# A change to a kernel

A Trainium2 kernel in raw Bass. Each change is traced through the code before it is run; then its result is given, and at the end why.

## The inputs

From the reference program:

~~~python
D_MODEL = 1024
BATCH = 1
SEQ = 256
DEPTH = 2
CONV_DIM = 512
CONV_WIDTH = 3
NSA_HEADS = 8
NSA_GROUPS = 2
HEADS_PER_GROUP = NSA_HEADS // NSA_GROUPS
HEAD_DIM = 64
ROT_DIM = HEAD_DIM // 4
ROPE_THETA = 500000.0
CMP_BLOCK = 32
CMP_STRIDE = 16
CMP_HIDDEN = 256
SLC_BLOCK = 64
N_SELECT = 16
WINDOW = 512
MEM_LEN = 256
MEM_HEADS = 4
MEM_HEAD_DIM = 128
D_FF = 2816
Q_BLOCK = 128
EPS = 1e-6
NEG = -1e30
BIG = 1e30
SPLIT_SIZES = (CONV_DIM, CONV_DIM, CONV_DIM, NSA_HEADS * HEAD_DIM, 6 * NSA_GROUPS * HEAD_DIM, 3 * NSA_HEADS, MEM_HEADS * MEM_HEAD_DIM, 3 * D_MODEL)
MIX_IN = 3 * CONV_DIM + NSA_HEADS * HEAD_DIM + 6 * NSA_GROUPS * HEAD_DIM + 3 * NSA_HEADS + MEM_HEADS * MEM_HEAD_DIM + 3 * D_MODEL
RMS_EPS = 1e-6
SSD_HEAD_DIM = 64
SSD_D_INNER = D_MODEL
SSD_HEADS = SSD_D_INNER // SSD_HEAD_DIM
SSD_GROUPS = 4
SSD_D_STATE = 128
SSD_CONV = 4
SSD_CHUNK = 256
SSD_CONV_DIM = SSD_D_INNER + 2 * SSD_GROUPS * SSD_D_STATE
DIL_HEAD_DIM = 64
DIL_HEADS_PER_GROUP = 8
def setup_inputs(seed=0):
    out = dict(first_inputs(seed))
    for name, value in second_inputs(seed + 1).items():
        if name != "x":
            out[name + "_2"] = value
    return out
def setup_inputs(seed=0):
    import zlib
    import numpy as np
    out = dict(_drawn_inputs(seed))
    spreads = {}
    factors = {'mem_norm': 6.194,
     'cmp_pos_k': 8.0,
     'cmp_k_b1': 31.362,
     'cmp_v_b1': 8.0,
     'even_conv_b_2': 8.0,
     'even_ssd_norm_w_2': 2.826,
     'even_q_norm_2': 8.0,
     'even_k_norm_2': 8.0,
     'odd_norm_w_2': 8.0,
     'odd_q_norm_2': 8.0,
     'odd_k_norm_2': 8.0}
    for name, (base, spread) in spreads.items():
        noise = np.random.default_rng([zlib.crc32(name.encode()), seed]).standard_normal(out[name].shape)
        drawn = base * np.exp(spread * noise) if base else spread * noise
        out[name] = jnp.asarray(drawn.astype(out[name].dtype))
    for name, factor in factors.items():
        out[name] = (out[name] * factor).astype(out[name].dtype)
    return out
~~~

## The kernel

This version passes the check below. Parts that the changes do not touch are left out, as marked.

~~~python
from contextlib import ExitStack
import concourse.bass as bass
import numpy as np
from concourse import mybir
F32 = mybir.dt.float32
F32R = mybir.dt.float32r
I32 = mybir.dt.int32
ALU = mybir.AluOpType
ACT = mybir.ActivationFunctionType
AX = mybir.AxisListType
P = 128
SEQ, NT = 256, 2
D, KD = 1024, 8
# ... lines 14 to 18 left out
NHEAD = 8
NCMP = SEQ // 16 - 1
ROT = 8
THETA = 500000.0
MAGIC = 1.5 * 2.0**23
SSD_H, DIL_H, MOBA_H = 16, 24, 16
EPS = 1e-6
NEG = -1e30
SCALE = HD**-0.5
# ... lines 28 to 34 stand in the diff
FFN_CHUNKS, A_CHUNKS, B_CHUNKS, A_LAST_CHUNKS, C_CHUNKS, D_CHUNKS = FT, 7, 1, 1, 2, 3
GATE_CHUNKS, EMPTY_CHUNKS, BRANCH_CHUNKS, OUT_CHUNKS = 8, 2, 4, 3
AT_KEYS = 0
AT_FFN1 = 1
AT_C = AT_FFN1 + FFN_CHUNKS
AT_A = AT_C + C_CHUNKS
# ... lines 41 to 44 left out
AT_EMPTY = AT_GATE + GATE_CHUNKS
AT_BRANCH = AT_EMPTY + EMPTY_CHUNKS
AT_OUT = AT_BRANCH + BRANCH_CHUNKS
# ... lines 48 to 62 left out
U_BRANCH, U_FFN2 = 3 * AT_BRANCH, 3 * AT_FFN2
U_EVEN, U_OB, U_OA = (3 * at for at in (AT_EA, AT_OB, AT_OA))
U_OUT, U_EO, U_OO = (3 * at for at in (AT_OUT, AT_EO, AT_OO))
N_OUT, N_EO, N_OO = KD, 12, 8
N_BRANCH = 12
# ... lines 68 to 71 left out
CMP_PLACES = [("gate", 0), ("gate", 1), ("gate", 2), ("cmp", 0)] + [("ring", n) for n in range(4)]
GATE_UNITS = [*range(U_GATE, U_GATE + N_GATE)]
BRANCH_UNITS = [*range(U_BRANCH, U_BRANCH + N_BRANCH)]
OUT_UNITS = [*range(U_OUT, U_OUT + N_OUT)]
# ... lines 76 to 78 left out
LAYER_SPLIT = [*range(U_FFN1, U_FFN1 + N_FFN), *MEMORY_UNITS, *AB_UNITS, *CMP_UNITS, *GATE_UNITS, *BRANCH_UNITS, *OUT_UNITS,
# ... lines 80 to 94 left out
EVEN_AT = {name: n for n, name in enumerate(EVEN_ORDER)}
# ... lines 96 to 104 left out
PLACES = 4
def place(u):
    if u in CMP_UNITS:
        return CMP_PLACES[u - CMP_UNITS[0]]
    for kind, first, n in (("gate", U_GATE, N_GATE), ("branch", U_BRANCH, N_BRANCH)):
        if first <= u < first + n:
            return kind, (u - first) % PLACES
# ... lines 112 to 120 left out
def held_before(u):
    kind, at = place(u)
    if u in CMP_UNITS:
        return U_FFN1 + N_FFN - 1
    if kind == "out":
        return GATE_UNITS[-1] if at < 3 else BRANCH_UNITS[-1]
    if kind == "held":
        return OUT_UNITS[-1]
# ... lines 129 to 133 left out
def occupants(units, used, before):
    turn = {u: n for n, u in enumerate(used)}
    last = {place(u): n - len(before) for n, u in enumerate(before) if place(u)[0] == "ring"}
    free_at = []
    for u in units:
# ... lines 139 to 141 left out
        free_at.append(max(last[place(u)] + 1, 1 - HIGHS))
# ... lines 143 to 152 left out
    + [("qm", 0), ("kc", 0), ("vc", 0)] + [("qm", h) for h in range(1, 4)]
)
ROPED = [("q", a) for a in range(4)] + [("kslc", 0), ("kwin", 0)]
MIX_UNITS = [("mem", h, 0) for h in range(4)] + [("nsa", a, branch) for a in range(4) for branch in range(2)]
EVEN_UNITS = [("dil", h, 0) for h in range(8)]
ODD_UNITS = [("moba", p, 0) for p in range(MOBA_H // 2)]
# ... lines 159 to 165 stand in the diff
def output_of(units, s):
    return s - units[s][2]
def gates_at(s):
    first = EARLY_GATES + 2 * min(s, 8) + max(min(s, len(MIX_UNITS)) - 8, 0)
    return range(first, first + (2 if s < 8 else 1 if s < len(MIX_UNITS) else 0))
class Jobs:
    def __init__(self):
        self.turn = dict.fromkeys(BANKS, 0)
        self.count = [0] * 8
        self.number = {}
    def add(self, ring, *name):
        at = FIRST_BANK[ring] + self.turn[ring] % BANKS[ring]
        self.turn[ring] += 1
        self.put(at, *name)
    def put(self, bank, *name):
        self.number[name] = (bank, self.count[bank])
        self.count[bank] += 1
# ... lines 183 to 189 left out
    def attention(self, tag, units):
        lag, outputs = LAG[tag], 0
        for s in range(len(units) + lag + 1):
# ... lines 193 to 195 left out
            if tag == "mix":
                for n in gates_at(s):
                    self.put(6 + n % 2, "gate", *divmod(n, 3))
# ... lines 199 to 201 left out
            if s > lag and units[s - lag - 1][2] == 0:
                if tag == "mix":
                    self.put(4 + outputs % 2, "PV", tag, s - lag - 1)
# ... lines 205 to 207 left out
    def ffn(self, f):
# ... lines 209 to 211 left out
        for t in range(FT):
            self.add("G", "ff", f, t)
            if t >= (NT if f else 0):
                self.put(2 + t % 2, "fu", f, t)
        self.four(("ffn_out", f))
def layer_jobs():
# ... lines 218 to 225 left out
    for n, (kind, at) in enumerate(MIX_TILES):
        if n < 3 * CF:
            j.put(n % 4, kind, at)
        else:
            j.add("G", kind, at)
    for kind, at in ROPED:
        j.add("T", "rot", kind, at)
    for i in range(NT):
        j.add("Y", "tok", i)
    for c in range(2):
        j.add("G", "hid", c)
    for n in range(EARLY_GATES):
        j.add("G", "gate", *divmod(n, 3))
# ... lines 239 to 246 stand in the diff
    return j
def tail_jobs():
    j = Jobs()
    j.norm("even")
    for t in range(16):
# ... lines 252 to 267 left out
    for t in range(4):
        j.put(2 + t % 2, "eg", t)
    for i in range(NT):
        j.put(2 + i, "eb", 8, i)
# ... lines 272 to 283 left out
    for s in range(MOBA_H // 2):
# ... lines 285 to 287 left out
        j.put(4 + s % 2, "og", s)
        j.put(6 + s % 2, "PV", "moba", s)
# ... lines 290 to 294 left out
CONST = {
    "ident": P, "inv": 1, "causal": 384, "dil": 2 * 512, "reach": 384,
    "cmp_add": 2 * NCMP, "cmp_one": 2 * NCMP, "upto": P, "ones": P, "rotate": P,
    "cos2": 2 * ROT, "sin2": 2 * ROT, "cos2_parity": 2 * ROT, "sin2_parity": 2 * ROT, "pair": 2 * NCMP,
# ... lines 299 to 309 left out
    at, found = 0, {}
# ... lines 311 to 314 left out
def build(nc, weights, par, par2, const, posts, x_in, mem_in, pos_in, out):
    ctx = ExitStack()
    with ctx:
# ... lines 318 to 325 left out
        psum = ctx.enter_context(nc.psum_tensor("psum", [P, 8, 512], F32))
        full = [sem(f"full{b}") for b in range(8)]
        free = [sem(f"free{b}") for b in range(8)]
        lay = [0]
        class Job:
            def __init__(self, *name, plus=0):
                part = FRONT if name in FRONT.number else LAYER if name in LAYER.number else TAIL
                self.at, n = part.number[name]
                self.bank = psum[:, self.at, :]
                layers_done = DEPTH if part is TAIL else lay[0]
                before = 0 if part is FRONT else layers_done * LAYER.count[self.at] + FRONT.count[self.at]
                self.round = before + n + plus
                self.full, self.free = full[self.at], free[self.at]
            def wait_empty(self, eng):
                eng.wait_ge(self.free, self.round + 1)
            def wait_full(self, eng):
                eng.wait_ge(self.full, self.round + 1)
            def wait_emptied(self, eng):
                eng.wait_ge(self.free, self.round + 2)
# ... lines 345 to 347 left out
        class Split:
            def __init__(self, u, it=0):
                tail = u >= U_EVEN
                table, room = (TAIL_SPLIT, TAIL_ROOM) if tail else (LAYER_SPLIT, LAYER_ROOM)
                if not tail and u >= 3 * LAYER_CHUNKS:
                    n = table.index(u - 3 * LAYER_CHUNKS)
                    free_at = len(LAYER_SPLIT) + room[n]
                    n += len(LAYER_SPLIT)
                else:
                    n = table.index(u)
                    free_at = room[n]
                before, rounds = ((DEPTH * len(LAYER_SPLIT), 0) if tail else
                                  (lay[0] * len(LAYER_SPLIT), lay[0] * (LAYER_CHUNKS // SLOTS)))
                before = before + it * (3 * SLOTS)
                self.slot, part = u // 3 % SLOTS, slice(u % 3 * UNIT, (u % 3 + 1) * UNIT)
                self.arrived = 16 * (rounds + it + (u // 3 // SLOTS + 1))
                self.room = before + (free_at + HIGHS)
                self.count = before + (n + 1)
                self.raw, self.low = ring[:, self.slot, part], ring_r[:, self.slot, part]
                kind, at = place(u)
                self.high = {"ring": highs, "cmp": cmp_highs, "gate": gate_highs, "branch": branch_highs, "out": out_highs,
                             "even_out": even_highs, "odd_out": odd_highs, "held": held_highs}[kind][at]
                if kind == "held":
                    self.low = held_lows[at]
            def like_high(self, ap):
                return like(ap, self.high)
            def half_rows(self, half):
                cols = slice(half * 512, (half + 1) * 512)
                high = self.high[:, cols] if len(self.high.shape) == 2 else self.high[:, 2 * half:2 * half + 2, :]
                return high, like(self.low[:, cols], self.high)
# ... lines 378 to 381 left out
        def high_part(eng, u, it=0):
            unit = Split(u, it)
            eng.wait_ge(w_full[unit.slot], unit.arrived)
            eng.wait_ge(h_room, unit.room)
            eng.activation(unit.high, unit.like_high(unit.raw), ACT.Copy).then_inc(h_ready, 1)
        def low_part(eng, u, it=0):
            unit = Split(u, it)
            eng.wait_ge(h_ready, unit.count)
            eng.tensor_tensor(unit.like_high(unit.low), unit.like_high(unit.raw), unit.high.bitcast(F32), ALU.subtract)\
                .then_inc(l_ready, 1)
# ... lines 392 to 412 left out
        REGION = 22656
        region, region_r = two_names("region", [P, REGION])
# ... lines 415 to 458 left out
        r1 = Space(region[:, :], REGION)
        sg = r1.take(KD * 3, SEQ)
# ... lines 461 to 464 left out
        hmT = region[:, r1.at - 8 * SEQ:r1.at].rearrange("p (k t) -> p k t", k=KD)
        at_q = r1.at
        ropes = r1.take(2, 6, SEQ)
        rope_in, rope_out = ropes[:, 0], ropes[:, 1]
        mergedT = ropes.rearrange("p a b t -> p (a b) t")[:, 0:KD, :]
        hv, vtok = r1.take(2, 2, 4, 32), r1.take(NT, 2 * P)
        at_mk = r1.at
        mkT, mv = r1.take(4, SEQ), r1.take(NT, 512)
        at_g = r1.at
        qmT = r1.take(4, SEQ)
        Pc, PcT = r1.take(NT, NHEAD, 32), r1.take(2, SEQ)
        vc, cstat = r1.take(2, HD), r1.take(4, NT * NHEAD)
        cs, hk = r1.take(NT, NHEAD, NCMP), r1.take(2, 2 * NCMP)
# ... lines 478 to 484 stand in the diff
        s2 = Space(PTflat, 2304)
        rt = s2.take(2, 2, SEQ)
        flat = s2.take(2, 16, 2, NCMP)
        r2 = Space(region[:, :], REGION)
        first_highs = r2.take(12, SEQ)
        even_mixedT = r2.take(12, SEQ)
        QK = r2.take(2, NT, DIL_H * HD)
        V = r2.take(NT, DIL_H * HD)
# ... lines 493 to 517 left out
        odd_qkT = region[:, 17408:17408 + 16 * SEQ].rearrange("p (t s) -> p t s", t=16)
# ... lines 519 to 527 left out
        hmL = region_r[:, at_q - KD * SEQ:at_q].rearrange("p (k t) -> p k t", k=KD)
        gate_highs = [region_r[:, at_h:at_h + UNIT], region_r[:, at_h + UNIT:at_h + 2 * UNIT],
                      act_r[:, :, :, :].rearrange("p a b t -> p (a b t)"),
                      region_r[:, at_q:at_q + UNIT]]
# ... lines 532 to 537 left out
        mergedL = tiles_of(region_r[:, at_q:at_q + KD * SEQ], KD)
# ... lines 539 to 542 left out
        held_lows = [region_r[:, a:a + UNIT] for a in (at_mk + UNIT, at_y, at_q)]
        g_late = region_r[:, at_q + 6 * SEQ:at_q + 12 * SEQ].rearrange("p (t h c) -> p t h c", t=3, h=2)
# ... lines 545 to 555 left out
        yH = region_r[:, at_mk:at_mk + 12 * SEQ].rearrange("p (k t) -> p k t", k=12)
        yL = region_r[:, at_y:at_y + 12 * SEQ].rearrange("p (k t) -> p k t", k=12)
        y_whole = region[:, at_y:at_y + 12 * SEQ].rearrange("p (k t) -> p k t", k=12)
        branch_highs = [lh_flat[:, n * UNIT:(n + 1) * UNIT] for n in range(PLACES)]
# ... lines 560 to 567 left out
        w_used = [sem(f"w_used{s}") for s in range(SLOTS)]
        h_ready, l_ready = sem("h_ready"), sem("l_ready")
        h_room = sem("h_room")
# ... lines 571 to 594 left out
        merged = sem("merged")
# ... lines 596 to 638 left out
        def prob_tiles(kind, s, b):
            if kind == "mem":
                at = [i * SEQ + n * P for n in range(NT) for i in range(NT)]
            elif kind == "dil":
# ... lines 643 to 667 left out
        def probs_of(kind, s):
# ... lines 669 to 672 left out
            return [(r, 2 * b + i) for b in range(BRANCHES[kind])
                    for i, r in enumerate(((b * 384, b * 384 + P), (b * 384 + P, b * 384 + 384)))]
        block = ctx.enter_context(nc.Block())
        @block.sync
        def _(sp):
# ... lines 678 to 688 left out
            def round_of_slots(r):
                for s in range(SLOTS):
                    sp.wait_ge(w_used[s], r + (s == LAST_SLOT))
# ... lines 692 to 701 left out
        def _(pool):
# ... lines 703 to 721 left out
            pool.wait_ge(l_ready, Split(U_EVEN + AHEAD_N - 1).count - 1)
            lows([U_EVEN + AHEAD_N - 1])
        @block.tensor
        def _(pe):
            lay[0] = 0
            used = []
            def mm(bank, lhsT, rhs, start, stop, signal=None):
# ... lines 729 to 731 left out
                elif used:
                    ins.then_inc(used.pop(0), 1)
            def turn(bank, tile, signal=None):
# ... lines 735 to 737 left out
                elif used:
                    ins.then_inc(used.pop(0), 1)
# ... lines 740 to 768 left out
            def products(out, lhs, rhs, start, stop, signal=None):
                pairs = ((0, 0), (0, 1), (1, 0))
                for n, (a, b) in enumerate(pairs):
                    mm(out, lhs[a], rhs[b], start and n == 0, stop and n == 2, signal if n == 2 else None)
            def four_rows(job, i, k, first, unit_at, done=lambda kk: None, between=None, parts="HLW"):
# ... lines 774 to 776 left out
                def input_highs():
# ... lines 778 to 780 left out
                    for kk in fours:
                        unit = Split(unit_at(kk // 2))
                        if i == 0 and kk % 2 == 0:
                            pe.wait_ge(h_ready, unit.count)
# ... lines 785 to 791 left out
                def weight_lows():
                    for kk in fours:
                        unit = Split(unit_at(kk // 2))
                        if i == 0 and kk % 2 == 0:
                            pe.wait_ge(l_ready, unit.count)
# ... lines 797 to 801 left out
            def split_tile(job, half, u, signal, it=0):
                unit = Split(u, it)
                to = job.bank[:, half * SEQ:(half + 1) * SEQ].rearrange("p (i t) -> p i t", i=NT)
                pe.wait_ge(h_ready, unit.count)
# ... lines 806 to 809 left out
                pe.wait_ge(l_ready, unit.count)
# ... lines 811 to 813 left out
            def wide_tile(job, u, signal, it=0):
                unit = Split(u, it)
                to = job.bank.rearrange("p (c t) -> p c t", c=2 * NT)
                pe.wait_ge(h_ready, unit.count)
                for kk in range(KD):
                    mm(to, unit.high[:, kk * P:(kk + 1) * P], h_both[:, kk, :, :], kk == 0, False)
                pe.wait_ge(l_ready, unit.count)
# ... lines 821 to 827 left out
            def ffn(f, k):
# ... lines 829 to 856 left out
                def down(t, it=0, first=False, last=False):
# ... lines 858 to 860 left out
                    pe.wait_ge(l_ready, unit.count)
# ... lines 862 to 870 left out
                both = [Job("ff", f, i) for i in range(NT)]
# ... lines 872 to 878 left out
                def turned(i):
                    both[i].wait_emptied(pe)
# ... lines 881 to 884 left out
                def first_down(i):
                    Job("gT", i).wait_emptied(pe)
                    unit = Split(at + 4)
                    pe.wait_ge(l_ready, unit.count)
# ... lines 889 to 908 left out
                def down_rows(t, i, halves=range(2)):
                    unit = Split(at + (3 * t + 4 if t < FT - 1 else 3 * t + 2))
                    if i == 0:
                        pe.wait_ge(gL_ready, parts_made(f, t))
                        pe.wait_ge(l_ready, unit.count)
# ... lines 914 to 946 left out
            def attention(tag, units, q_of, k_of, v_of, extra=None, before=None):
# ... lines 948 to 1002 left out
                def branch_outputs(s):
                    _, a, branch = units[s]
# ... lines 1005 to 1010 left out
                    for n in range(NT):
                        for g in range(2):
                            pt = PTs[:, s % 2, g * 384:(g + 1) * 384]
                            rows = job.bank[g * HD:(g + 1) * HD, :]
                            todo.append((rows[:, n * P:SEQ], v_of(s, g)[n], pt[:, n * SEQ:SEQ + n * P], branch == n == 0))
                    if branch:
                        for g in range(2):
                            some = slice(32 * a, 32 * a + 32)
                            todo.append((job.bank[g * HD:(g + 1) * HD, 0:SEQ], vc[some, g, :], PcT[some, g, :], False))
                    for n, (o, v, p, first) in enumerate(todo):
                        last = n == len(todo) - 1
                        mm(o, v, p, first, bool(branch) and n >= len(todo) - 2,
                           (job.full if branch else slc_read) if last else None)
                def outputs(s):
# ... lines 1025 to 1037 left out
                    if kind == "mem":
                        pt = PTs[:, s % 2, :]
                        for n in range(NT):
                            todo.append((job.bank[:, 0:SEQ], v_of(s, 0)[n], pt[:, n * SEQ:(n + 1) * SEQ]))
                    else:
                        pt = PTs[:, s % 2, 0:1024].rearrange("p (i c n) -> p i c n", i=NT, c=4)
                        for n in range(NT):
                            todo.append((job.bank[half, 0:SEQ].rearrange("p (i n) -> p i n", i=NT), v_of(s, 0)[n], pt[:, :, n, :]))
                        for b in (1, 2):
                            for i in range(NT):
                                todo.append((job.bank[half, i * P:(i + 1) * P], v_of(s, b)[i], pt[:, i, 1 + b, :]))
                    for n, (o, v, p) in enumerate(todo):
# ... lines 1050 to 1063 left out
            def mixer(k):
                pe.wait_ge(hmL_ready, lay[0] + 1)
                unit, job = Split(MEMORY_UNITS[0]), Job("mk", 3)
                pe.wait_ge(l_ready, unit.count)
                job.wait_empty(pe)
                for kk in range(KD):
                    products(job.bank[:, 0:SEQ], [w[:, kk * P:(kk + 1) * P] for w in (unit.high, unit.low)],
                             [h[:, kk, :] for h in (hmH, hmL)], kk == 0, kk == KD - 1, job.full if kk == KD - 1 else None)
                used.append(h_room)
                jobs = [Job("mv", i) for i in range(NT)]
                for kk in range(KD):
                    if kk == 4:
                        used.append(w_used[AT_C % SLOTS])
                    if kk in (4, 5):
                        norm("mix", k, [kk - 4])
                    unit = Split(MEMORY_UNITS[1 + kk // 2])
                    pe.wait_ge(l_ready, unit.count)
                    for i, job in enumerate(jobs):
                        if kk == 0:
                            job.wait_empty(pe)
                        products(job.bank, [h[:, kk, i * P:(i + 1) * P] for h in (hmH, hmL)],
                                 [w[:, kk % 2 * 512:(kk % 2 + 1) * 512] for w in (unit.high, unit.low)],
                                 kk == 0, kk == KD - 1, job.full if kk == KD - 1 else None)
                    if kk % 2:
                        used.append(h_room)
                used.append(w_used[(AT_C + 1) % SLOTS])
# ... lines 1090 to 1102 left out
                def token_tiles():
                    pe.wait_ge(l_ready, Split(U_B + N_B - 1).count)
                    ws = [H_ring[:, U_B % HIGHS * UNIT:(U_B % HIGHS + N_B) * UNIT], ring_r[:, AT_B % SLOTS, :]]
                    for i in range(NT):
                        job = Job("tok", i)
                        job.wait_empty(pe)
                        for kk in range(KD):
                            products(job.bank[:, 0:280], [h[:, i, kk, :] for h in (hH, hL)],
                                     [w[:, kk * 280:(kk + 1) * 280] for w in ws],
                                     kk == 0, kk == KD - 1, job.full if kk == KD - 1 else None)
                    used.extend([h_room] * N_B + [w_used[AT_B % SLOTS]])
                for n, (kind, at) in enumerate(MIX_TILES):
# ... lines 1115 to 1117 left out
                    if n % 3 == 2:
                        used.append(w_used[mix_unit(n) // 3 % SLOTS])
                    rotated()
                    if (kind, at) in ROPED:
                        turn_next.append((kind, at))
                def gate_tile(n):
                    m, b = divmod(n, 3)
                    split_feature(Job("gate", m, b), U_GATE + n)
                    if b == 2:
                        used.append(w_used[(AT_GATE + m) % SLOTS])
                    if n in (3 * GATE_CHUNKS - 3, 3 * GATE_CHUNKS - 2):
                        empty = AT_EMPTY + n - (3 * GATE_CHUNKS - 3)
                        chunk(empty)
                        used.append(w_used[empty % SLOTS])
                def hidden_turned(c):
# ... lines 1133 to 1135 left out
                    for m in range(2):
                        mm(job.bank[:, m * P:m * P + 2 * NCMP], usb[0:4 * NCMP, c, m * P:(m + 1) * P],
                           C("pair")[0:4 * NCMP, :], True, True, job.full if m else None)
                for c in range(2):
# ... lines 1140 to 1142 left out
                    for n in range(4):
                        u = CMP_UNITS[4 * c + n]
                        unit = Split(u)
                        for part, (ready, w) in enumerate(((h_ready, unit.high), (l_ready, unit.low))):
                            pe.wait_ge(ready, unit.count)
# ... lines 1148 to 1152 left out
                        used.append(h_room)
                        if u % 3 == 2 or u == CMP_UNITS[-1]:
                            used.append(w_used[u // 3 % SLOTS])
# ... lines 1156 to 1198 left out
                def k_of(s, g):
                    kind, a, branch = MIX_UNITS[s]
                    return mkT[:, a, :] if kind == "mem" else rope_out[g * HD:(g + 1) * HD, 4 + branch, :]
                def v_of(s, g):
                    kind, a, branch = MIX_UNITS[s]
                    if kind == "mem":
                        return [mv[:, n, a * P:(a + 1) * P] for n in range(NT)]
                    at = branch * P + g * HD
                    return [vtok[:, n, at:at + HD] for n in range(NT)]
                pe.wait_ge(rope_ready, (lay[0] + 1) * len(ROPED))
# ... lines 1209 to 1231 stand in the diff
                def mixed_rows(i, some, by_half=False):
                    project_rows("mixed", U_OUT, KD, lambda kk: (mergedH[:, kk, :], mergedL[:, kk, :]), merged_split, i, some,
                                 by_half)
                mixed_rows(0, range(KD))
                mixed_rows(1, range(0, 6))
                norm(("ffn", 1), k + 1, [0])
                mixed_rows(1, range(6, KD), True)
            def project_rows(name, first, k, parts, before, i, some, by_half=False):
                jobs = [Job(name, 2 * i + half) for half in range(2)]
                for n, half in [(n, half) for half in range(2) for n in some] if by_half else \
                        [(n, half) for n in some for half in range(2)]:
                    unit, job = Split(first + n), jobs[half]
                    if i == 0 and half == 0:
                        before(n)
                        pe.wait_ge(l_ready, unit.count)
# ... lines 1247 to 1249 left out
                    products(like(job.bank, rows[0]), [h[:, i * P:(i + 1) * P] for h in parts(n)], rows,
                             n == 0, n == k - 1, job.full if n == k - 1 else None)
                    if i and half:
                        used.append(h_room)
                        if n % 3 == 2 or n == k - 1:
                            used.append(w_used[(first + n) // 3 % SLOTS])
            def token_block(name, c, u, last, weave=lambda j: None, parts=(hH, hL)):
                jobs = [Job(name, c, i) for i in range(NT)]
                for kk in range(KD):
                    unit = Split(u + kk // 2)
                    if kk % 2 == 0:
                        pe.wait_ge(l_ready, unit.count)
                    for i, job in enumerate(jobs):
                        if kk == 0:
                            job.wait_empty(pe)
                        products(job.bank, [h[:, i, kk, :] for h in parts],
                                 [w[:, kk % 2 * 512:(kk % 2 + 1) * 512] for w in (unit.high, unit.low)],
# ... lines 1267 to 1270 left out
            def unit_used(u, last):
                used.append(h_room)
                if u % 3 == 2 or u == last:
                    used.append(w_used[u // 3 % SLOTS])
# ... lines 1275 to 1287 left out
            def body():
                used[:] = [w_used[LAST_SLOT], h_room]
# ... lines 1290 to 1292 left out
                assert used == [w_used[LAST_SLOT], h_room] and used[1] is h_room
# ... lines 1294 to 1297 left out
            def even_tile(kind, t):
                u = even_unit(kind, t)
                split_feature(Job(kind, t), u)
                if u % 3 == 2 or u == last_even:
                    used.append(w_used[u // 3 % SLOTS])
# ... lines 1303 to 1322 left out
            unit = Split(even_unit("dt"))
# ... lines 1324 to 1326 left out
            pe.wait_ge(h_ready, unit.count)
            for kk in range(KD):
                mm(to, unit.high[:, kk * SSD_H:(kk + 1) * SSD_H], h_both[:, kk, :, :], kk == 0, False)
            pe.wait_ge(l_ready, unit.count)
            for kk in range(KD):
                mm(to[:, NT:2 * NT, :], unit.low[:, kk * SSD_H:(kk + 1) * SSD_H], hH[:, :, kk, :], False, kk == KD - 1,
# ... lines 1333 to 1338 left out
            for i in range(NT):
# ... lines 1340 to 1343 left out
                elif used:
                    ins.then_inc(used.pop(0), 1)
# ... lines 1346 to 1384 left out
            def last_rows(kk):
                u = even_unit("eb", 8, kk // 2)
                unit = Split(u)
                pe.wait_ge(l_ready, unit.count)
                for i in range(NT):
# ... lines 1390 to 1392 left out
                    products(job.bank, [h[:, i, kk, :] for h in (hH_parity, hL_parity)],
                             [w[:, kk % 2 * 512:(kk % 2 + 1) * 512] for w in (unit.high, unit.low)],
# ... lines 1395 to 1500 left out
        def _(act_):
            lay[0] = 0
            own = Own(act_, sem("act_own"), ACT_OWN)
# ... lines 1504 to 1620 left out
            def copy(job, dst, src, func=ACT.Copy, **kw):
                job.wait_full(act_)
                act_.activation(dst, src, func, **kw).then_inc(job.free, 1)
# ... lines 1624 to 1626 left out
            def attention(tag, units, extra=None):
                base = unit_base(tag)
                def exps(s):
# ... lines 1630 to 1633 left out
                    for n, ((a, b), c) in enumerate(todo):
# ... lines 1635 to 1639 left out
                def evacuate(s, branches):
                    kind = units[s][0]
                    for b in branches:
                        job = Job("PT", tag, s, b)
                        if b == 0 and s >= 2:
                            before, a, branch = units[s - 2]
                            if before == "nsa" and branch == 0:
# ... lines 1647 to 1662 left out
            def mixer(k):
# ... lines 1664 to 1676 left out
                def token_copied(i):
# ... lines 1678 to 1680 left out
                    copy(job, gate[:, i, :], job.bank[:, 2 * P:2 * P + 24], ACT.Sigmoid)
                for n, (kind, at) in enumerate(MIX_TILES):
# ... lines 1683 to 1693 left out
                    elif (kind, at) in ROPED:
                        copy(job, rope_in[:, ROPED.index((kind, at)), :], job.bank[:, 0:SEQ])
                    elif kind == "qm":
# ... lines 1697 to 1735 left out
                def gate_copy(n):
                    job = Job("gate", *divmod(n, 3))
                    copy(job, sg[:, n, :], job.bank[:, 0:SEQ], ACT.Tanh, scale=0.5)
# ... lines 1739 to 1749 left out
                def gates(s):
# ... lines 1751 to 1754 left out
                    if s == 1:
                        job = Job("cmp_PT")
                        copy(job, PcT, job.bank.rearrange("p (g t) -> p g t", g=2))
                    if s in Y_STEPS:
                        branch_high(Y_STEPS.index(s))
                    if s >= len(MIX_UNITS):
                        high_part(act_, BRANCH_UNITS[s - len(MIX_UNITS)])
                def branch_high(g):
# ... lines 1763 to 1766 left out
                    elif g == 1:
# ... lines 1768 to 1770 left out
                    act_.activation(yH[:, a:b, :], y_whole[:, a:b, :], ACT.Copy).then_inc(yH_ready, 1)
                attention("mix", MIX_UNITS, gates)
                for n in range(2):
                    branch_high(4 + n)
                    high_part(act_, BRANCH_UNITS[2 + n])
                table(ACT.Sqrt)
                for u in BRANCH_UNITS[PLACES:] + OUT_UNITS[:3]:
# ... lines 1778 to 1788 stand in the diff
                for u in OUT_UNITS[5:]:
                    high_part(act_, u)
                split(U_FFN2, 0, AHEAD_2)
                for i in range(NT):
                    post("mixed", 1.0, [i], doubled=True)
# ... lines 1794 to 1803 left out
            act_.activation(small[:, 14:15], eps, ACT.Copy).then_inc(h_room, HIGHS - 1)
# ... lines 1805 to 1845 left out
            def block_copied(c, turned=((), (), (), ()), root_at=None):
# ... lines 1847 to 1860 left out
                for i in range(NT):
# ... lines 1862 to 1864 left out
                    elif c < 9:
# ... lines 1866 to 1898 left out
            for n in range(8):
# ... lines 1900 to 1903 left out
                elif n == 6:
# ... lines 1905 to 1951 left out
            for c in range(6):
                split(U_OB, HIGHS if c == 0 else 4 * c + 4, min(4 * c + 8, N_OB + 4))
                for i in range(NT):
                    job = Job("ob", c, i)
                    dst = QK[:, c // 2, i] if c < 4 else V[:, i, :]
                    copy(job, dst[:, c % 2 * 512:(c % 2 + 1) * 512], job.bank)
# ... lines 1958 to 1983 left out
        def _(dve):
            lay[0] = 0
            own = Own(dve, sem("dve_own"), DVE_OWN)
# ... lines 1987 to 2046 left out
            def ffn(f, k, gain):
# ... lines 2048 to 2051 left out
                def ahead_lows():
                    dve.wait_ge(l_ready, Split(first + ahead).count - 1)
                    split(first, ahead, HIGHS)
                def gated(t, it=0):
# ... lines 2056 to 2058 left out
                    high, low = gated_parts(f, t)
# ... lines 2060 to 2067 left out
                    dve.tensor_copy(high, g).then_inc(g_steps, 1)
                    dve.wait_ge(g_steps, 2 * before + 2)
                    dve.tensor_tensor(low, g, high.bitcast(F32), ALU.subtract).then_inc(gL_ready, 1)
# ... lines 2071 to 2119 left out
            def attention(tag, units, evacuate, extra=None, gate_low=lambda n: None):
                base = unit_base(tag)
                def front(s):
# ... lines 2123 to 2127 left out
                    if kind == "dil":
                        jobs = [Job("S", tag, s, b) for b in range(2)]
                        both = psum[:, jobs[0].at:jobs[1].at + 1, :]
# ... lines 2131 to 2165 left out
                def back(s):
                    kind, a, branch = units[s]
# ... lines 2168 to 2172 left out
                    if kind == "nsa":
                        w = gate.rearrange("p i (g h) -> p g i h", g=2)[:, :, :, 3 * a + 1 + branch]
# ... lines 2175 to 2177 left out
                    for n, ((u, v), c) in enumerate(todo):
# ... lines 2179 to 2203 left out
            def mixer(k, p):
# ... lines 2205 to 2207 left out
                low_part(dve, MEMORY_UNITS[4])
                norm("mix", k, A("gm"), tiles=[1])
                dve.wait_ge(const_in, 16)
                for u in AB_UNITS[:HIGHS]:
                    low_part(dve, u)
# ... lines 2213 to 2229 left out
                for n, (kind, at) in enumerate(MIX_TILES):
                    if 1 <= n < N_A:
                        low_part(dve, AB_UNITS[n + HIGHS - 1])
                    elif n == N_A:
                        for u in AB_UNITS[-1:] + CMP_UNITS[:4]:
                            low_part(dve, u)
# ... lines 2236 to 2248 left out
                    elif kind == "bg":
# ... lines 2250 to 2253 left out
                    elif kind in ("kc", "vc"):
                        c = 0 if kind == "kc" else 1
                        pos = A("posk" if c == 0 else "posv").rearrange("p (two j) -> p two j", two=2)
                        job.wait_full(dve)
                        for g in range(2):
                            own_rows = slice(g * HD, (g + 1) * HD)
                            for odd in range(2):
                                rows = slice(odd * HD, (odd + 1) * HD)
                                tokens = job.bank[own_rows, 0:SEQ]\
                                    .rearrange("p (n j two) -> p two j n", j=8, two=2)[:, odd]
# ... lines 2264 to 2271 left out
                    elif kind == "qm" and 1 <= at < 3:
# ... lines 2273 to 2281 left out
                    if (kind, at) in ROPED:
                        pending.append((kind, at))
                for u in CMP_UNITS[4:]:
                    low_part(dve, u)
                for u in GATE_UNITS[:3]:
                    low_part(dve, u)
# ... lines 2288 to 2305 left out
                low_part(dve, GATE_UNITS[3])
# ... lines 2307 to 2316 left out
                g0 = gate.rearrange("p i (h b) -> p i h b", b=3)[:, :, :, 0]
# ... lines 2318 to 2326 left out
                low_part(dve, GATE_UNITS[4])
# ... lines 2328 to 2331 left out
                def branch_low(g):
                    a, b = Y_GROUPS[g]
                    dve.wait_ge(yH_ready, len(Y_GROUPS) * lay[0] + g + 1)
                    dve.tensor_tensor(yL[:, a:b, :], y_whole[:, a:b, :], yH[:, a:b, :].bitcast(F32), ALU.subtract)\
                        .then_inc(yL_ready, 1)
                def lows(s):
                    if s - 1 in Y_STEPS:
                        branch_low(Y_STEPS.index(s - 1))
                    if s > len(MIX_UNITS):
                        for u in BRANCH_UNITS[s - len(MIX_UNITS) - 1:][:1]:
                            if s < len(MIX_UNITS) + 3:
                                low_part(dve, u)
                def gate_low(n):
                    if n < N_GATE:
                        low_part(dve, GATE_UNITS[n])
                attention("mix", MIX_UNITS, evacuate, lows, gate_low)
                for g in (4, 5):
                    branch_low(g)
                for u in BRANCH_UNITS[2:4]:
                    low_part(dve, u)
                def merged_low(g):
                    a, b = MERGED_GROUPS[g]
# ... lines 2354 to 2377 stand in the diff
                            own(ins)
                            own.settle()
# ... lines 2380 to 2386 stand in the diff
                split(U_FFN2, 0, AHEAD_2)
                for i in range(NT):
                    post("mixed", p, 1, lay[0] + 1, [i])
                    if i == 1:
                        split(U_FFN2, AHEAD_2, AHEAD_2 + 1)
                    scaled(i, k + 1)
# ... lines 2393 to 2472 left out
            def lows_to(n):
                for u in TAIL_SPLIT[lows_done[0]:min(n, N_EVEN)]:
                    low_part(dve, u)
# ... lines 2476 to 2478 left out
            dve.wait_ge(l_ready, Split(U_EVEN + AHEAD_N).count - 1)
# ... lines 2480 to 2501 left out
            def heads_normed(n, heads, copied, gains, between=None):
# ... lines 2503 to 2511 left out
                for qk in range(2):
# ... lines 2513 to 2539 left out
                    for i in range(NT):
# ... lines 2541 to 2548 left out
                        for j, (u, z) in enumerate(((a, c), (b, s), (b, c), (a, s))):
# ... lines 2550 to 2848 left out
        at = 0
# ... lines 2850 to 2855 left out
def layer_chunks(v, l):
    def ffn(w_in, w_out, rows_first):
        a, b = ([mtile(w_in, z + t * P) for t in range(FT)] for z in (0, FF))
        o = [w_out[t * P:(t + 1) * P] for t in range(FT)]
        both = [np.concatenate([t[:, k * P:(k + 1) * P] for t in (a[0], a[1], b[0], b[1])], 1) for k in range(KD)]
# ... lines 2861 to 2892 left out
    branch = (v["w_branch_conv"][l], nsa, v["w_branch_mem"][l])
# ... lines 2894 to 2966 left out
    ins = {
        k: nc.dram_tensor(f"in_{k}", a.shape, mybir.dt.from_np(a.dtype), kind="ExternalInput").ap()
        for k, a in arrays.items()
    }
# ... lines 2971 to 2976 left out
~~~

## The check

Each version is built for the chip and then run in the instruction-level simulator with its race detector on. The run must end, and the outputs must be finite and agree with the reference within bounds. A version can fail by a data race, a semaphore race, a deadlock, NaN or inf, wrong values, a read of memory that it has not written, or a refusal by the build. The simulator fills memory that was never written with NaN and refuses most reads of bytes that still belong to an earlier tile. The race detector takes semaphore waits and drains, with what follows from them, as order. Queue order serves between TensorE's matmuls and transposes, except in the row-tile case below; on another engine it does not order a compute instruction's write after an earlier compute instruction's read, whatever the distance. It also counts as data races, when nothing orders them, two engines on one PSUM bank and 32-partition quadrant, reads included; two matmuls from different row tiles of one tiling mode into one bank and quadrant; and two Pool instructions in which different Q7 cores both read or both write the same 16 partitions, the cores being counted from each operand's start partition. A wait on an engine's compute instruction covers its earlier compute instructions. Most reads of SBUF or PSUM bytes last written under another tensor's name are refused, padding included.

## Change 1, to the kernel above

~~~diff
--- before.py
+++ after.py
@@ -28,7 +28,7 @@
 SCALE_MEM = 128**-0.5
 CHUNK, SLOTS = 3072, 4
 LINE, LEAD, SHIFT = 128, 96, 16
-ACT_OWN, DVE_OWN = 26, 116
+ACT_OWN, DVE_OWN = 26, 112
 TWO_PI = (6.28125, 0.0019350051879882812, 3.0199159795e-07)
 PI_BELOW = 3.1415925
 MTILE = KD * P
@@ -159,7 +159,7 @@
 def mix_unit(n):
     return U_A + n if n < N_A else 3 * AT_A_LAST + n - N_A
 Y_STEPS = (7, 8, 10, 12)
-BRANCH_ORDER = [(0, 0), (1, 0), (0, 1), (0, 2), (1, 1), (1, 2)] + [(m, b) for m in range(2, KD) for b in range(3)]
+BRANCH_PAIRS = [(p, b) for p in range(KD // 2) for b in range(3)]
 LAG = {"mix": 2, "dil": 2, "moba": 1}
 SCORE_BUFFERS = 3
 BRANCHES = {"nsa": 2, "mem": 1, "dil": 2, "moba": 2}
@@ -239,8 +239,8 @@
     for name in (("hidT", 0), ("hidT", 1), ("cmp_kv",), ("cmp_S", 0), ("cmp_S", 1), ("cmp_PT",)):
         j.add("T", *name)
     j.attention("mix", MIX_UNITS)
-    for n, (m, b) in enumerate(BRANCH_ORDER):
-        j.put(n % 4, "branch", m, b)
+    for n, pair in enumerate(BRANCH_PAIRS):
+        j.put(n % 4, "branch", *pair)
     j.four("mixed")
     j.ffn(1)
     assert all(j.turn[r] % BANKS[r] == 0 for r in BANKS), j.turn
@@ -478,7 +478,7 @@
         gate, kcT = r1.take(NT, 24), r1.take(2, NCMP)
         at_h = -(-r1.at // LINE) * LINE
         assert at_h + 2 * UNIT <= REGION
-        mt = PcT
+        mt = region[:, at_q + KD * SEQ:at_q + 12 * SEQ].rearrange("p (b m t) -> p b m t", b=2, m=2)
         s1 = Space(Sflat, 2304)
         usb, cu, cacc = s1.take(2, SEQ), s1.take(2, SEQ + 2), s1.take(2, SEQ)
         cosT, sinT = s1.take(SEQ), s1.take(SEQ)
@@ -1209,23 +1209,25 @@
                 all_emptied(pe, [(n, i) for n in ("tok", "mv") for i in range(NT)]
                             + [(n, h) for n in ("qm", "mk") for h in range(4)])
                 attention("mix", MIX_UNITS, q_of, k_of, v_of, gates)
-                for m, b in BRANCH_ORDER:
-                    job = Job("branch", m, b)
+                for p, b in BRANCH_PAIRS:
+                    job = Job("branch", p, b)
                     job.wait_empty(pe)
-                    if m == 0:
+                    if p == 0:
                         pe.wait_ge(yL_ready, len(Y_GROUPS) * lay[0] + (1 if b == 0 else len(Y_GROUPS)))
-                    n = 3 * m + b
-                    unit = Split(U_BRANCH + n // 2)
-                    pe.wait_ge(l_ready, unit.count)
-                    for kk in range(4):
-                        at = n % 2 * 512 + kk * P
-                        products(job.bank[:, 0:SEQ], [w[:, at:at + P] for w in (unit.high, unit.low)],
-                                 [y[:, 4 * b + kk, :] for y in (yH, yL)],
-                                 kk == 0, kk == 3, job.full if kk == 3 else None)
-                    if (n % 2 and n != 3) or n == 2:
-                        used.append(h_room)
-                    if n % 6 == 5:
-                        used.append(w_used[(AT_BRANCH + n // 6) % SLOTS])
+                    for half in range(2):
+                        n = 3 * (2 * p + half) + b
+                        unit = Split(U_BRANCH + n // 2)
+                        pe.wait_ge(l_ready, unit.count)
+                        for kk in range(4):
+                            at = n % 2 * 512 + kk * P
+                            products(job.bank[:, half * SEQ:(half + 1) * SEQ],
+                                     [w[:, at:at + P] for w in (unit.high, unit.low)],
+                                     [y[:, 4 * b + kk, :] for y in (yH, yL)],
+                                     kk == 0, kk == 3, job.full if half and kk == 3 else None)
+                        if (b, half) in ((1, 0), (2, 0), (2, 1)):
+                            used.append(h_room)
+                    if b == 2:
+                        used.append(w_used[(AT_BRANCH + p) % SLOTS])
                 def merged_split(kk):
                     done = sum(kk >= b for _, b in MERGED_GROUPS)
                     pe.wait_ge(mL_ready, len(MERGED_GROUPS) * lay[0] + done + 1)
@@ -1778,11 +1780,11 @@
                     high_part(act_, u)
                 def merged_high(g):
                     a, b = MERGED_GROUPS[g]
-                    act_.wait_ge(merged, KD * lay[0] + b)
+                    act_.wait_ge(merged, (KD * lay[0] + b) // 2)
                     act_.activation(mergedH[:, a:b, :], mergedT[:, a:b, :], ACT.Copy).then_inc(mH_ready, 1)
                 merged_high(0)
                 merged_high(1)
-                Job("branch", KD - 1, 2).wait_full(act_)
+                Job("branch", KD // 2 - 1, 2).wait_full(act_)
                 for u in OUT_UNITS[3:5]:
                     high_part(act_, u)
                 merged_high(2)
@@ -2354,24 +2356,25 @@
                     dve.wait_ge(mH_ready, len(MERGED_GROUPS) * lay[0] + g + 1)
                     dve.tensor_tensor(mergedL[:, a:b, :], mergedT[:, a:b, :], mergedH[:, a:b, :].bitcast(F32), ALU.subtract)\
                         .then_inc(mL_ready, 1)
-                out_lows = {(6, 1): 0, (6, 2): 1, (7, 0): 2}
-                for m, b in BRANCH_ORDER:
-                    n = 3 * m + b
-                    if n % 2 == 0 and 4 <= n // 2 + 2 < N_BRANCH:
-                        low_part(dve, BRANCH_UNITS[n // 2 + 2])
-                    if (m, b) in out_lows:
-                        low_part(dve, OUT_UNITS[out_lows[m, b]])
-                    if (m, b) == (7, 1):
+                for n, (p, b) in enumerate(BRANCH_PAIRS):
+                    if PLACES <= n + 3 < N_BRANCH:
+                        low_part(dve, BRANCH_UNITS[n + 3])
+                    elif n + 3 >= N_BRANCH:
+                        low_part(dve, OUT_UNITS[n + 3 - N_BRANCH])
+                    if n == len(BRANCH_PAIRS) - 1:
                         merged_low(0)
-                    job = Job("branch", m, b)
+                    job = Job("branch", p, b)
                     job.wait_full(dve)
-                    Job("gate", m, b).wait_emptied(dve)
-                    dst = mergedT[:, m, :] if b == 0 else mt[:, b - 1, :]
-                    dve.scalar_tensor_tensor(dst, sg[:, 3 * m + b, :], 1.0, job.bank[:, 0:SEQ], ALU.add, ALU.mult)\
+                    for half in range(2):
+                        Job("gate", 2 * p + half, b).wait_emptied(dve)
+                    both = mergedT[:, 2 * p:2 * p + 2, :]
+                    dst = mt[:, b - 1] if b else both
+                    dve.scalar_tensor_tensor(dst, sg[:, 6 * p + b:6 * p + b + 4:3, :], 1.0,
+                                             job.bank.rearrange("p (m t) -> p m t", m=2), ALU.add, ALU.mult)\
                         .then_inc(job.free, 1)
                     job.wait_emptied(dve)
                     if b:
-                        ins = dve.tensor_tensor(mergedT[:, m, :], mergedT[:, m, :], mt[:, b - 1, :], ALU.add)
+                        ins = dve.tensor_tensor(both, both, mt[:, b - 1], ALU.add)
                         if b == 2:
                             ins.then_inc(merged, 1)
                         else:
@@ -2380,7 +2383,7 @@
                 merged_low(1)
                 for u in OUT_UNITS[3:5]:
                     low_part(dve, u)
-                dve.wait_ge(merged, KD * lay[0] + KD)
+                dve.wait_ge(merged, KD // 2 * (lay[0] + 1))
                 merged_low(2)
                 for u in OUT_UNITS[5:]:
                     low_part(dve, u)
~~~

### Trace

**1. Diff in order.**
- DVE_OWN goes from 116 to 112.
- BRANCH_ORDER (24 entries) becomes BRANCH_PAIRS (12 entries of p, b).
- `layer_jobs` puts 12 branch jobs on banks 0–3.
- `mt` moves from PcT to `region` columns at_q+8·SEQ to at_q+12·SEQ, shaped [P,2,2,256].
- PE: one job holds two 256-column halves; h_room, w_used and yL_ready handling is rewritten.
- ACT: the `merged` thresholds are halved, and the last branch job is renamed.
- DVE: low_part schedule, paired scalar_tensor_tensor and add, `merged` counted per pair.

**2. DVE_OWN.** `own(ins)` follows the add with b == 1. Before there were 8 such adds per layer, now there are 4. 116 − 4 = 112, which matches a count kept per layer. The body of Own is left out, so only the difference can be compared, and it agrees.

**3. Jobs and banks.** Twelve jobs on n % 4 give three per bank. `put` moves `count` but not `turn`, so the assertion on `turn` is unaffected. `Job.round` comes from the same table for PE, ACT and DVE. The printed uses of "branch" all take p in 0..3, and ACT names (3, 2), the last.

**4. Two groups in one PSUM bank.** Half 0 writes columns 0–255, half 1 columns 256–511. Does half 1's start destroy half 0? By the Trainium skill's PSUM page, the first matmul's flag clears the bits of the whole 2 KiB bank but not the data. Half 0 has finished its twelve matmuls before half 1 begins, so nothing more accumulates there. `hidden_turned` already issues two start groups in one bank. `job.full if half and kk == 3` fires only after both halves, and PE matmuls complete in order. DVE then reads all 512 written columns.

**5. Weight indices.** n = 3(2p+half)+b and the unit is n//2. For p=0 the units visited are: b=0 → 0, 1; b=1 → 0, 2; b=2 → 1, 2. Last uses are (1,0) for unit 0, (2,0) for unit 1, (2,1) for unit 2, exactly the tuple given to h_room. For p=3 the units are 9, 10, 11, in the same order. Release order therefore stays 0, 1, 2, …, 11, as the old n=1, 2, 5, 7, … did. w_used after b=2 covers chunk p, units 3p..3p+2: four in all.

**6. yL wait.** With p == 0 and b == 0, one group is awaited; both halves read y tiles 0–3, as the old (0,0) and (1,0) did. b=1 waits for all groups.

**7. Can the low_part schedule deadlock?** Units 0–3 are made before the loop. Step n makes unit n+3 for n=1..8 (units 4..11), then OUT 0, 1, 2 at n=9, 10, 11. Table order is kept.
- Step 1, unit 4: needs unit 0's release, popped by the first matmul of job 1, half 1. That needs unit 2, already made.
- Step 3, unit 6: needs unit 2's release, popped by job 3's first matmul, which waits for unit 3 and bank 3 only.
- Step 4, unit 7: needs unit 3's release, in job 4 half 1; that waits for unit 5 (step 2) and bank 0 emptied at step 0. Job 3 half 1 used unit 4 (step 1).
- Step 6, unit 9: needs unit 5's release at job 6's first matmul; unit 6 was made at step 3 and bank 2 emptied at step 2.
- Step 8, unit 11: needs unit 7's release in job 8 half 1; unit 8 came at step 5.
- Jobs 9–11 read units 9, 10, 11, made at steps 6, 7, 8.

No cycle. Branch chunk 0's w_used pops in job 3, and chunk AT_OUT reuses that slot; OUT 0's high needs only the gate release.

**8. End of the loop.** At n=11 `merged_low(0)` waits for ACT's `merged_high(0)`. `merged` is 3 after p=2, so a group end up to 6 is met. ACT reaches it after the highs of OUT[:3], which need no later DVE step. OUT 3 and 4 may need unit 11's release, popped by the first `mixed_rows` matmul. That needs mL group 0 and OUT 0's low, both made by DVE without OUT 3.

**9. Halved thresholds.** `(KD * lay[0] + b) // 2` is exact for an even b; an odd b would round down and let ACT read a tile still being summed. MERGED_GROUPS is left out. The split of `mixed_rows` at 6 and `merged_high(1)` preceding the last job's wait fit an end of 6, but do not prove it. The final wait, KD//2·(lay+1), equals 4 increments per layer. If lay[0] is a runtime value, `//` must be an operation the builder lowers; no printed line decides it.

**10. New place of mt.** at_q+8·SEQ..12·SEQ is rope_out tiles 2–5; mergedT takes the first eight of the twelve tiles, so they are disjoint. Last printed readers of rope_out are PE score matmuls. DVE writes mt first after job (0,1) is full, a later PE instruction, so those reads are covered. Both blocks are written by scalar_tensor_tensor under `region` before the add reads them. g_late later overlaps these columns through region_r; DVE has by then waited for the last add through `merged`, so its own writes are ordered. gate_highs[3] and the third held low lie in mergedT's first four tiles, away from mt. out_highs is left out, so its placement cannot be checked.

**11. Reuse of mt on DVE.** After pair p, the b=2 add reads mt[:,1] with no immediate wait. The next write of mt[:,1] comes after the next pair's b=1 `own.settle()`, whose wait covers the earlier add. mt[:,0] is settled directly. Each stt is followed by `job.wait_emptied(dve)`, so the add sees landed data; the b=1 add is settled before the b=2 add reads it.

**12. Shapes.** `sg[:, 6p+b:6p+b+4:3]` gives 6p+b and 6p+b+3, the gates of both tiles; at p=3, b=2 these are 20 and 23, with stop 24 the bound. All operands are [P,2,256]; one input is PSUM, and the add's SBUF inputs start at partition 0. Both gate jobs are awaited.

**13. Weighing.** No printed line yields a failure. The riskiest access is ACT's read of mergedT at the halved count, resting on unseen group ends; next is mt over rope_out, closed by `job.wait_full(dve)` before the write and `dve.wait_ge(merged, KD // 2 * (lay[0] + 1))` after. The forecast is a pass, with a data race at an odd group end as the main alternative.

Verdict before the run: it passes the check (chance of passing: 80 in 100).

### Result

The version deadlocked.

~~~text
DeadlockException: Deadlock detected!
simulate(): machine quiescent with 18 timeline(s) still parked — deadlock:
  core 0 I-10320: parked on SemWait { wait: SyncWait { sync_type: semaphore, id: 150, ant_name: Some("x_ready"), wait_mode: sem_ge_imm, wait_value: Some(5), wait_reg: None }, receive_overhead_ns: 8 }
  core 0 I-13379: parked on SemWait { wait: SyncWait { sync_type: semaphore, id: 155, ant_name: Some("post_left"), wait_mode: sem_ge_imm, wait_value: Some(7), wait_reg: None }, receive_overhead_ns: 7 }
  core 0 I-133: parked on SemWait { wait: SyncWait { sync_type: semaphore, id: 127, ant_name: Some("nH_ready"), wait_mode: sem_ge_imm, wait_value: Some(13), wait_reg: None }, receive_overhead_ns: 35 }
[cut]
~~~

## Trying a fix

The message parks one wait each on `x_ready` at 5, `post_left` at 7 and `nH_ready` at 13. It is cut, so most of the 18 parked timelines, and likely the first blocker, are not shown. Recounting units, releases and banks through the twelve jobs finds no cycle there. What changed its scale is `merged`: `ins.then_inc(merged, 1)` now runs four times a layer where eight were counted. Any waiter in a left-out line that still counts KD tiles, likely one on a queue feeding the later stages, would never be met. The floor in `(KD * lay[0] + b) // 2`, named in step 9, would also release an odd group end one tile early. A repair must keep `merged` in tiles: each pair adds 2, and the printed waits return to tile counts. That serves hidden waiters too.

~~~diff
--- before.py
+++ after.py
@@ -1781,5 +1781,5 @@
                 def merged_high(g):
                     a, b = MERGED_GROUPS[g]
-                    act_.wait_ge(merged, (KD * lay[0] + b) // 2)
+                    act_.wait_ge(merged, KD * lay[0] + b)
                     act_.activation(mergedH[:, a:b, :], mergedT[:, a:b, :], ACT.Copy).then_inc(mH_ready, 1)
                 merged_high(0)
@@ -2377,5 +2377,5 @@
                         ins = dve.tensor_tensor(both, both, mt[:, b - 1], ALU.add)
                         if b == 2:
-                            ins.then_inc(merged, 1)
+                            ins.then_inc(merged, 2)
                         else:
                             own(ins)
@@ -2384,5 +2384,5 @@
                 for u in OUT_UNITS[3:5]:
                     low_part(dve, u)
-                dve.wait_ge(merged, KD // 2 * (lay[0] + 1))
+                dve.wait_ge(merged, KD * lay[0] + KD)
                 merged_low(2)
                 for u in OUT_UNITS[5:]:
~~~

Four pairs now add eight to `merged`, so every wait counted in tiles is met once its pair is summed, and an odd group end rounds up to a finished pair. The risk is that no left-out waiter exists and the blocker lies elsewhere. A first group ending at 7 would also block, since `merged_low(0)` precedes the last pair's add. The diagnosis rests on a cut message, so the odds are modest. Chance of passing: 36 in 100.

The patched version deadlocked.

~~~text
DeadlockException: Deadlock detected!
simulate(): machine quiescent with 18 timeline(s) still parked — deadlock:
  core 0 I-10320: parked on DeviceAcquire { device: Engine { engine: Activation, component: WAIT_STAGE }, role: OTHER, parts: DeviceParts { mask: 65535, mode: 0 } }
  core 0 I-10320: parked on SemWait { wait: SyncWait { sync_type: semaphore, id: 150, ant_name: Some("x_ready"), wait_mode: sem_ge_imm, wait_value: Some(5), wait_reg: None }, receive_overhead_ns: 8 }
  core 0 I-10322: parked on DeviceAcquire { device: Engine { engine: Activation, component: WAIT_STAGE }, role: OTHER, parts: DeviceParts { mask: 65535, mode: 0 } }
  core 0 I-10324: parked on DeviceAcquire { device: Engine { engine: Activation, component: WAIT_STAGE }, role: OTHER, parts: DeviceParts { mask: 65535, mode: 0 } }
[cut]
~~~

### A second try, on top of the first

The first try's cause was wrong: counting `merged` in tiles leaves I-10320 (likely on ScalarE) parked on `x_ready` at 5; the I-10322 and I-10324 lines only queue behind it, and the rest is cut. The fault is a name. On DVE the function is `def mixer(k, p):`, and change 1 writes `for n, (p, b) in enumerate(BRANCH_PAIRS):` inside it. The old loop used m and b. After the new one p is 3, and `post("mixed", p, 1, lay[0] + 1, [i])` receives that 3 in place of the argument. The post likely derives its `post_left` count from p, so 7 is never reached, `x_ready` never reaches 5 and `nH_ready` never 13. The repair must leave the parameter alone, so the DVE loop variable takes another name. The PE loop stands in `def mixer(k):`, which has no such parameter.

~~~diff
--- before.py
+++ after.py
@@ -2357,5 +2357,5 @@
                     dve.tensor_tensor(mergedL[:, a:b, :], mergedT[:, a:b, :], mergedH[:, a:b, :].bitcast(F32), ALU.subtract)\
                         .then_inc(mL_ready, 1)
-                for n, (p, b) in enumerate(BRANCH_PAIRS):
+                for n, (pair, b) in enumerate(BRANCH_PAIRS):
                     if PLACES <= n + 3 < N_BRANCH:
                         low_part(dve, BRANCH_UNITS[n + 3])
@@ -2364,11 +2364,11 @@
                     if n == len(BRANCH_PAIRS) - 1:
                         merged_low(0)
-                    job = Job("branch", p, b)
+                    job = Job("branch", pair, b)
                     job.wait_full(dve)
                     for half in range(2):
-                        Job("gate", 2 * p + half, b).wait_emptied(dve)
-                    both = mergedT[:, 2 * p:2 * p + 2, :]
+                        Job("gate", 2 * pair + half, b).wait_emptied(dve)
+                    both = mergedT[:, 2 * pair:2 * pair + 2, :]
                     dst = mt[:, b - 1] if b else both
-                    dve.scalar_tensor_tensor(dst, sg[:, 6 * p + b:6 * p + b + 4:3, :], 1.0,
+                    dve.scalar_tensor_tensor(dst, sg[:, 6 * pair + b:6 * pair + b + 4:3, :], 1.0,
                                              job.bank.rearrange("p (m t) -> p m t", m=2), ALU.add, ALU.mult)\
                         .then_inc(job.free, 1)
~~~

With `pair` as the loop variable, p keeps the caller's value through the posts, so their counts and parameters are those of the passing version. The twelve jobs are otherwise unchanged, and `merged` by 2 keeps every group end safe. What the deadlock may have hidden is a race on the new place of `mt` over `rope_out`, or a memory overlap in a left-out view. The trace found its printed readers ordered, so a pass is likely. Chance of passing: 86 in 100.

The patched version passed the check.

The patched version passes; a chip run was not made. The rename cures the fault and gives up nothing of the change. The first try's three `merged` hunks stayed in, though its run deadlocked on the same `x_ready` wait. Their need is not shown. The left-out waiter that they were meant for was a guess, as is how `post` turns p into a count.

## Why change 1 failed

The rule that decides the case is Python's scoping: a `for` target is a local name of its function, so the last trip's value, here `KD // 2 - 1`, stays for every later line. Before change 1 the later `post` call was protected by `for m, b in BRANCH_ORDER:`, which never bound `p`.

The waits that the messages list are part of the emitted program, and the Trainium skill's page on debugging hangs names unsatisfiable waits as a cause, so a chip would be expected to hang too.

The trace in hindsight. Step 1 names the entries "p, b", but no step compares them with the parameters of DVE's `mixer`. Step 1 records "handling is rewritten" for PE and "paired scalar_tensor_tensor and add" for DVE, and step 13 concludes "No printed line yields a failure". No step checked whether `p` kept its value in the unchanged code after the loop.

The function's header, the new target and the `post` call below the loop are all printed, and would have proved a wrong argument before the run, so step 13's sentence is false. That the outcome is a deadlock depends on the unprinted `post`.

Step 7's "No cycle" recounts correctly for the weight units and banks, but it covered only the loop. Step 9's doubt about an odd group end was not what failed here. The patched version counts `merged` in tiles, so its pass does not settle where the group ends lie.

To carry over. When a change renames or adds a loop target inside a builder function, compare the new names with that function's parameters and other local names, and look for later uses after the loop, unchanged lines included. The last trip's value reaches them.
